# A change to a kernel

A Trainium2 kernel in raw Bass for eight cores. Each change is traced through the code before it is run; then its result is given, and at the end why.

## The inputs

From the reference program:

~~~python
D_MODEL = 1024
BATCH = 4
SEQ = 4096
DEPTH = 1
D_PLE = 256
D_MIX = 2 * D_MODEL
D_SSM = D_MIX // 2
D_CONF = D_MIX - D_SSM
SSM_HEAD_DIM = 64
SSM_HEADS = D_SSM // SSM_HEAD_DIM
SSM_GROUPS = 2
SSM_HPG = SSM_HEADS // SSM_GROUPS
SSM_STATE = 128
SSM_CONV_K = 4
CHUNK = 128
CONF_K = 31
LN_EPS = 1e-5
RMS_EPS = 1e-5
COLS = (D_SSM,
        D_SSM,
        SSM_GROUPS * SSM_STATE,
        SSM_GROUPS * SSM_STATE,
        SSM_HEADS,
        2 * D_CONF,
        D_CONF)
D_IN_PROJ = sum(COLS)
SPLITS = tuple(int(s) for s in np.cumsum(COLS)[:-1])
DEEPNORM_ALPHA = (2.0 * DEPTH) ** 0.25
DEEPNORM_BETA = (8.0 * DEPTH) ** -0.25
def setup_inputs(seed: int = 0) -> dict:
    key = jax.random.key(seed)
    ks = jax.random.split(key, 26)
    nrm = jax.random.normal
    f32 = jnp.float32
    x = nrm(ks[0], (BATCH, SEQ, D_MODEL), f32)
    p = nrm(ks[1], (DEPTH, BATCH, SEQ, D_PLE), f32)
    ln_emb_g = 1.0 + 0.02 * nrm(ks[2], (D_MODEL,), f32)
    ln_emb_b = 0.02 * nrm(ks[3], (D_MODEL,), f32)
    w_in = nrm(ks[4], (DEPTH, D_MODEL, D_IN_PROJ), f32) * D_MODEL ** -0.5
    d_xbc = D_SSM + 2 * SSM_GROUPS * SSM_STATE
    ssm_conv_w = nrm(ks[5], (DEPTH, SSM_CONV_K, d_xbc), f32) * SSM_CONV_K ** -0.5
    ssm_conv_b = 0.02 * nrm(ks[6], (DEPTH, d_xbc), f32)
    dt0 = jnp.exp(jax.random.uniform(ks[7], (DEPTH, SSM_HEADS), f32, np.log(1e-3), np.log(1e-1)))
    dt_bias = dt0 + jnp.log(-jnp.expm1(-dt0))
    a_log = jnp.log(jax.random.uniform(ks[8], (DEPTH, SSM_HEADS), f32, 1.0, 16.0))
    d_skip = 1.0 + 0.1 * nrm(ks[9], (DEPTH, SSM_HEADS), f32)
    ssm_norm_g = 1.0 + 0.02 * nrm(ks[10], (DEPTH, D_SSM), f32)
    b_glu = 0.02 * nrm(ks[11], (DEPTH, 2 * D_CONF), f32)
    conf_conv_w = nrm(ks[12], (DEPTH, CONF_K, D_CONF), f32) * CONF_K ** -0.5
    conf_conv_b = 0.02 * nrm(ks[13], (DEPTH, D_CONF), f32)
    conf_ln_g = 1.0 + 0.02 * nrm(ks[14], (DEPTH, D_CONF), f32)
    conf_ln_b = 0.02 * nrm(ks[15], (DEPTH, D_CONF), f32)
    w_out = nrm(ks[16], (DEPTH, D_MIX, D_MODEL), f32) * (DEEPNORM_BETA * (2.0 / (D_MIX + D_MODEL)) ** 0.5)
    b_out = 0.02 * nrm(ks[17], (DEPTH, D_MODEL), f32)
    ln1_g = 1.0 + 0.02 * nrm(ks[18], (DEPTH, D_MODEL), f32)
    ln1_b = 0.02 * nrm(ks[19], (DEPTH, D_MODEL), f32)
    w_ple_gate = nrm(ks[20], (DEPTH, D_MODEL, D_MODEL), f32) * D_MODEL ** -0.5
    w_ple_proj = nrm(ks[21], (DEPTH, D_PLE, D_MODEL), f32) * (DEEPNORM_BETA * (2.0 / (D_PLE + D_MODEL)) ** 0.5)
    ln2_g = 1.0 + 0.02 * nrm(ks[22], (DEPTH, D_MODEL), f32)
    ln2_b = 0.02 * nrm(ks[23], (DEPTH, D_MODEL), f32)
    return {"x": x, "p": p, "ln_emb_g": ln_emb_g, "ln_emb_b": ln_emb_b, "w_in": w_in,
            "ssm_conv_w": ssm_conv_w, "ssm_conv_b": ssm_conv_b, "dt_bias": dt_bias,
            "a_log": a_log, "d_skip": d_skip, "ssm_norm_g": ssm_norm_g, "b_glu": b_glu,
            "conf_conv_w": conf_conv_w, "conf_conv_b": conf_conv_b, "conf_ln_g": conf_ln_g,
            "conf_ln_b": conf_ln_b, "w_out": w_out, "b_out": b_out, "ln1_g": ln1_g,
            "ln1_b": ln1_b, "w_ple_gate": w_ple_gate, "w_ple_proj": w_ple_proj,
            "ln2_g": ln2_g, "ln2_b": ln2_b}
~~~

## The kernel

This version passes the check below. Parts that the changes do not touch are left out, as marked.

~~~python
import numpy as np
from contextlib import ExitStack
import concourse.bass as bass
import concourse.mybir as mybir
from concourse.bass_utils import run_bass_kernel_spmd
F32 = mybir.dt.float32
BF16 = mybir.dt.bfloat16
I32 = mybir.dt.int32
AF = mybir.ActivationFunctionType
ALU = mybir.AluOpType
D_MODEL = 1024
SEQ = 4096
# ... lines 13 to 17 left out
LN_EPS = 1e-5
# ... lines 19 to 27 left out
    def mark(self, ins):
        ins.then_inc(self.sem, 1)
        self.n += 1
    def wait(self, eng):
        if self.n > 0:
            eng.wait_ge(self.sem, self.n)
def seed_rsqrt(e, ve, y, n):
    return e.tensor_scalar(out=y[:, 0:n].bitcast(I32), in0=ve[:, 0:n].bitcast(I32), scalar1=-0.5, scalar2=MAGIC, op0=ALU.mult,
                           op1=ALU.add)
def newton(e, tk, ve, y, tb, n):
    for it in range(2):
        tk.mark(e.tensor_tensor(out=tb[:, 0:n], in0=y[:, 0:n], in1=y[:, 0:n], op=ALU.mult))
        tk.wait(e)
        tk.mark(e.tensor_tensor(out=tb[:, 0:n], in0=tb[:, 0:n], in1=ve[:, 0:n], op=ALU.mult))
        tk.wait(e)
        tk.mark(e.tensor_scalar(out=tb[:, 0:n], in0=tb[:, 0:n], scalar1=-0.5, scalar2=1.5, op0=ALU.mult, op1=ALU.add))
        tk.wait(e)
        last = e.tensor_tensor(out=y[:, 0:n], in0=y[:, 0:n], in1=tb[:, 0:n], op=ALU.mult)
        if it == 0:
            tk.mark(last)
            tk.wait(e)
    return last
def newton_stt(e, tk, ve, y, tb, n):
    for it in range(2):
        tk.mark(e.tensor_tensor(out=tb[:, 0:n], in0=y[:, 0:n], in1=y[:, 0:n], op=ALU.mult))
        tk.wait(e)
        tk.mark(e.scalar_tensor_tensor(out=tb[:, 0:n], in0=tb[:, 0:n], scalar=-0.5, in1=ve[:, 0:n], op0=ALU.mult, op1=ALU.mult))
        tk.wait(e)
        last = e.scalar_tensor_tensor(out=y[:, 0:n], in0=tb[:, 0:n], scalar=1.5, in1=y[:, 0:n], op0=ALU.add, op1=ALU.mult)
        if it == 0:
            tk.mark(last)
            tk.wait(e)
    return last
class Shared:
    pass
def newsem(nc, sems, name):
    sems.append(nc.alloc_semaphore(name=name))
# ... lines 65 to 68 left out
def sb(nc, st, name, shape, dt, side=None):
    if side is None:
        return st.enter_context(nc.sbuf_tensor(name if name.endswith("_s") else name + "_s", list(shape), dt))
    return st.enter_context(nc.sbuf_tensor(name if name.endswith("_s") else name + "_s", list(shape), dt, side=side))
def hilo_rows(e, tk, dst, f1, hf, c0, n):
    tk.mark(e.tensor_copy(out=dst[0:1, c0:c0 + n], in_=f1[0:1, 0:n]))
    tk.mark(e.tensor_copy(out=dst[32:33, c0:c0 + n], in_=f1[32:33, 0:n]))
    tk.wait(e)
    tk.mark(e.tensor_copy(out=hf[32:33, 0:n], in_=dst[32:33, c0:c0 + n]))
    tk.wait(e)
    return e.tensor_tensor(out=dst[32:33, c0:c0 + n], in0=f1[32:33, 0:n], in1=hf[32:33, 0:n], op=ALU.subtract)
def phase_ssd(nc, g):
    st = ExitStack()
# ... lines 82 to 96 left out
    xn = [sb(nc, st, f"xn{j}", [128, 2, 1024], BF16) for j in range(2)]
    bst = [sb(nc, st, f"bst{j}", [128, 2, 6], F32) for j in range(2)]
    mv = [sb(nc, st, f"mv{j}", [128, 2, 2], F32) for j in range(3)]
# ... lines 100 to 106 stand in the diff
    xdt = [sb(nc, st, f"xdt{j}", [128, 1024], BF16) for j in range(2)]
    xdd = [sb(nc, st, f"xdd{j}", [128, 1024], BF16) for j in range(2)]
    B_tm = [sb(nc, st, f"B_tm{j}", [128, 256], BF16) for j in range(2)]
    cbm = [sb(nc, st, f"cbm{j}", [128, 256], F32) for j in range(2)]
    R = [sb(nc, st, f"R{j}", [51, 2048], BF16) for j in range(2)]
# ... lines 112 to 133 left out
    uh = dead[:, 2048:2304].rearrange("p (i f t) -> p i f t", i=8, f=4)
    sgh = dead[:, 2304:2368].bitcast(F32)
    def N(name):
        return newsem(nc, sems, "A_" + name)
    const_ld, xin_ld = N("const_ld"), [N(f"xin_ld{j}") for j in range(6)]
    wx_ld, wb_ld, wc_ld, wdt_ld, wz_ld = [N(f"wx_ld{j}") for j in range(4)], N("wb_ld"), N("wc_ld"), N("wdt_ld"), N("wz_ld")
    ident, konst, dg4, dDk, rk, abc_ok, dh_ok = N("ident"), N("konst"), N("dg4"), N("dDk"), N("rk"), N("abc_ok"), N("dh_ok")
    st_ok, rs_ok, xn_ok, lnT, hT_ok, hal_cp = N("st_ok"), N("rs_ok"), N("xn_ok"), N("lnT"), N("hT_ok"), N("hal_cp")
    pj, raw_ok, conv, xc_ok, zd, gz_ok = N("pj"), N("raw_ok"), N("conv"), N("xc_ok"), N("zd"), N("gz_ok")
    dtr, v_ok, e_ok, adt_ok, cum, exi_ok, ex_ok = N("dtr"), N("v_ok"), N("e_ok"), N("adt_ok"), N("cum"), N("exi_ok"), N("ex_ok")
    dec_ok, wpre_ok, chl, chl_ok = N("dec_ok"), N("wpre_ok"), N("chl"), N("chl_ok")
    t3_ok, t3_st, L_ld, R_ld = N("t3_ok"), N("t3_st"), N("L_ld"), [N("R_ld0"), N("R_ld1")]
    xT, bT, xdt_ok, xdd_ok, btm_ok, cbm_ok = N("xT"), N("bT"), N("xdt_ok"), N("xdd_ok"), N("btm_ok"), N("cbm_ok")
    seg, lq_ok, mt_ok, yoff, yo_ev, yd, yt_ok = N("seg"), N("lq_ok"), N("mt_ok"), N("yoff"), N("yo_ev"), N("yd"), N("yt_ok")
    snew, sdec, sadd, sbf_ok = N("snew"), N("sdec"), N("sadd"), N("sbf_ok")
    ytg, ss_ok, rms_ok, yn_ok, ynT, ys_ok, ys_st = N("ytg"), N("ss_ok"), N("rms_ok"), N("yn_ok"), N("ynT"), N("ys_ok"), [N("ys_st0"), N("ys_st1")]
    yn_last = N("yn_last")
    gb, ga, hb, sg_ok, s1_ok, u_ok, u_st = N("gb"), N("ga"), N("hb"), N("sg_ok"), N("s1_ok"), N("u_ok"), [N("u_st0"), N("u_st1")]
    sgh_ok, uh_ok, uh_st = N("sgh_ok"), N("uh_ok"), N("uh_st")
    tkd, tkp, tka = Tick(N("dve_chain")), Tick(N("pool_chain")), Tick(N("act_chain"))
    NCONST = 7
    hal_at = {}
    def n0(q):
        return 10 * q if q <= 4 else 40 + 12 * (q - 4)
    T_AT = {1: 2, 3: 3, 5: 4, 7: 5, 9: 6, 11: 7, 14: 8, 17: 9, 20: 10, 23: 11, 30: 12, 33: 13, 40: 14, 43: 15}
# ... lines 159 to 163 left out
    def XC(q):
        return x_g if q == 2 else x_c[(q + 1) % 2] if q >= 3 else x_c[q]
# ... lines 166 to 173 left out
    def sp(e):
# ... lines 175 to 178 left out
        def load_R(c):
# ... lines 180 to 184 left out
            e.dma_start(out=R[c % 2][48:51, :].rearrange("r (h l) -> r h l", h=16),
# ... lines 186 to 199 left out
            e.dma_start(out=g.YS_d[:, :, mi * 128:(mi + 1) * 128], in_=ysT[c % 2][:, :, :]).then_inc(ys_st[c % 2], 16)
        def store_u(i):
            e.wait_ge(u_ok, i + 1)
# ... lines 203 to 208 stand in the diff
            load_x(i)
        load_L(4)
        load_R(16)
        load_R(17)
        for s in range(5, 9):
            for h in range(2):
# ... lines 215 to 220 left out
                if c0 >= 18:
                    store_ys(c0 - 2)
                    store_ys(c0 - 1)
# ... lines 224 to 233 stand in the diff
            e.wait_ge(ys_st[j], 16 * 8)
            e.wait_ge(u_st[j], 16 * 4)
        e.wait_ge(uh_st, 16 * 8)
    def pool(e):
        tkp.mark(e.memset(g.identf[:, :], 0.0))
        tkp.wait(e)
        tkp.mark(e.affine_select(out=g.identf[:, :], in_=g.identf[:, :], pattern=[[-1, 128]], compare_op=ALU.not_equal,
                                 fill=1.0, base=0, channel_multiplier=1))
        for j in range(4):
# ... lines 243 to 249 left out
        def ln_chain(r):
            e.wait_ge(st_ok, 2 * r + 2)
            y = g.rstd[:, 2 * r:2 * r + 2]
            m = mv[r % 3]
            tkp.mark(e.tensor_scalar_add(out=lve[:, :], in0=m[:, :, 1], scalar1=LN_EPS))
            tkp.mark(e.tensor_scalar_mul(out=lnm[:, :], in0=m[:, :, 0], scalar1=-1.0))
            tkp.wait(e)
            tkp.mark(seed_rsqrt(e, lve, y, 2))
            tkp.wait(e)
            tkp.mark(newton(e, tkp, lve, y, ltb, 2))
            tkp.wait(e)
            e.tensor_tensor(out=g.nmr[:, 2 * r:2 * r + 2], in0=lnm[:, :], in1=y, op=ALU.mult).then_inc(rs_ok, 1)
            e.wait_ge(rs_ok, r + 1)
# ... lines 263 to 302 left out
        e.tensor_scalar(out=NEGM[:, :, :], in0=U[:, :].unsqueeze(1).to_broadcast([128, 4, 128]), scalar1=30000.0, scalar2=-30000.0,
                        op0=ALU.mult, op1=ALU.add).then_inc(rk, 1)
        for j in range(2):
            tkp.mark(e.memset(R[j][:, :], 0.0))
            tkp.mark(e.memset(L[j][:, :, :], 1.0))
            for r in range(3):
                tkp.wait(e)
                ins = e.affine_select(out=R[j][:, :].rearrange("p (h l) -> p h l", h=16),
                                      in_=R[j][:, :].rearrange("p (h l) -> p h l", h=16), pattern=[[-1, 16], [0, 128]],
# ... lines 312 to 320 left out
        for s in range(5, 9):
            if s == 5:
                e.dma_start(out=g.taps[:, :, :], in_=g.c31s_d[:, :, :]).then_inc(g.tap_ld, 16)
                for t_, d_ in ((g.bga, g.bga_d), (g.bgb, g.bgb_d)):
                    e.dma_start(out=t_[:, :], in_=d_[:, :]).then_inc(g.tap_ld, 16)
                d32 = dfm32[:, :]
                tkp.mark(e.tensor_tensor(out=d32, in0=g.identf[:, 0:32], in1=g.identf[:, 32:64], op=ALU.add))
                tkp.wait(e)
                tkp.mark(e.tensor_tensor(out=d32, in0=d32, in1=g.identf[:, 64:96], op=ALU.add))
                tkp.wait(e)
                tkp.mark(e.tensor_tensor(out=d32, in0=d32, in1=g.identf[:, 96:128], op=ALU.add))
# ... lines 332 to 336 left out
            for h in range(2):
# ... lines 338 to 375 left out
                tkp.mark(e.tensor_scalar(out=rve[:, :], in0=ss[pr % 2][:, :], scalar1=1.0 / 512.0, scalar2=RMS_EPS,
                                         op0=ALU.mult, op1=ALU.add))
                tkp.wait(e)
                tkp.mark(seed_rsqrt(e, rve, y, 4))
                tkp.wait(e)
                newton(e, tkp, rve, y, rtb, 4).then_inc(rms_ok, 1)
# ... lines 382 to 393 left out
    def dve(e):
        def stats(i):
            e.wait_ge(xin_ld[i % 6], 16 * (i // 6 + 1))
            if i >= 6:
                e.wait_ge(rs_ok, i // 2 - 2)
            if i >= 2:
                e.wait_ge(st_ok, i - 1)
            for c in range(2):
                tkd.mark(e.bn_stats(out=bst[i % 2][:, c, :], in_=big[:, i % 6, c * 512:(c + 1) * 512]))
            tkd.wait(e)
            e.bn_aggr(out=mv[(i // 2) % 3][:, i % 2, :], in_=bst[i % 2][:, :, :]).then_inc(st_ok, 1)
        def hT_evac(r):
# ... lines 406 to 413 left out
            for k in range(8):
                ins = e.tensor_scalar(out=g.hT[:, q % 4, k, (r % 2) * 256:(r % 2) * 256 + 256].rearrange("p (a t) -> p a t", a=2),
                                      in0=src[:, :, k, :], scalar1=g.g0fm[:, k:k + 1], scalar2=g.b0fm[:, k:k + 1],
                                      op0=ALU.mult, op1=ALU.add)
# ... lines 418 to 439 left out
        def soft_a(src, n, c0):
            k = n // 16
            tkd.wait(e)
            tkd.mark(e.tensor_tensor(out=v3(v_[:, 0:n], k), in0=v3(src, k), in1=dtb[:, :].unsqueeze(1).to_broadcast([128, k, 16]),
                                     op=ALU.add))
# ... lines 445 to 496 left out
        def dt_b(q):
            e.wait_ge(e_ok, q - 2)
            if q >= 6:
                e.wait_ge(yd, 2 * 4 * (q - 5))
# ... lines 501 to 508 left out
        def xdt_ev(c):
            mi, q = c - 16, c // 4
            e.wait_ge(xT, c + 1)
            if mi >= 2:
                e.wait_ge(xdd_ok, min(c - 1, 31))
                e.wait_ge(yd, 2 * (mi - 1))
# ... lines 515 to 525 left out
        def mt(c, qq):
# ... lines 527 to 529 left out
            if qq == 0:
                e.wait_ge(cbm_ok, mi + 1)
                if mi >= 2:
                    e.wait_ge(yd, 2 * (mi - 1))
# ... lines 534 to 549 left out
        def yd_add(c):
            mi = c - 16
            for gg in range(2):
                e.wait_ge(yd, 2 * mi + gg + 1)
                e.wait_ge(yo_ev, 2 * mi + gg + 1)
                sl = slice(gg * 512, (gg + 1) * 512)
                e.tensor_tensor(out=yt[c % 2][:, sl], in0=yt[c % 2][:, sl], in1=g.PS[6 + gg][:, :],
                                op=ALU.add).then_inc(yt_ok, 1)
        def s_add(c):
            mi = c - 16
            e.wait_ge(sdec, mi + 1)
            for gg in range(2):
                e.wait_ge(snew, 32 + 2 * mi + gg + 1)
                sl = slice(gg * 512, (gg + 1) * 512)
                e.tensor_tensor(out=S[:, sl], in0=S[:, sl], in1=g.PS[4 + gg][:, :], op=ALU.add).then_inc(sadd, 1)
        def glu(i):
# ... lines 566 to 573 left out
            if i >= 2:
                e.wait_ge(u_st[i % 2], 16 * (i // 2))
            e.scalar_tensor_tensor(out=u_fm[i % 2], in0=g.PS[1][:, :].rearrange("p (t f) -> p f t", f=4), scalar=g.bga[:, i:i + 1],
                                   in1=sgA.rearrange("p (t f) -> p f t", f=4), op0=ALU.add, op1=ALU.mult).then_inc(u_ok, 1)
        def halo_glu(i):
            e.wait_ge(sgh_ok, i + 1)
            if i > 0:
                e.wait_ge(uh_ok, i)
# ... lines 582 to 586 left out
            e.tensor_scalar_mul(out=uh[:, i, :, :], in0=sgh.rearrange("p (t f) -> p f t", f=4),
                                scalar1=g.flag[:, 0:1]).then_inc(uh_ok, 1)
# ... lines 589 to 594 left out
        tkd.mark(e.tensor_copy(out=dhi_b[:, :], in_=dfm[:, :]))
# ... lines 596 to 600 left out
        tkd.mark(e.tensor_scalar_mul(out=abc[:, :], in0=abc[:, :], scalar1=-1.0))
# ... lines 602 to 714 left out
        tkd.mark(e.tensor_scalar(out=rve[:, :], in0=ss[1][:, :], scalar1=1.0 / 512.0, scalar2=RMS_EPS, op0=ALU.mult, op1=ALU.add))
# ... lines 716 to 718 left out
        newton_stt(e, tkd, rve, y, rtb, 4).then_inc(rms_ok, 1)
# ... lines 720 to 727 left out
    def act(e):
        def xn_ev(r):
            for i in (2 * r, 2 * r + 1):
                e.wait_ge(rs_ok, r + 1)
# ... lines 732 to 748 left out
        def silu(n):
            q, m = tile_of(n)
            e.wait_ge(conv, n + 1)
            if q >= 3:
                if q < 6:
                    e.wait_ge(bT, (4, 8, 16)[q - 3])
                else:
                    e.wait_ge(yd, 2 * 4 * (q - 5))
# ... lines 757 to 765 left out
        def btm(c):
# ... lines 767 to 769 left out
            e.activation(out=B_tm[c % 2][:, :], in_=g.psb(3)[:, 0:256], func=AF.Copy).then_inc(btm_ok, 1)
# ... lines 771 to 817 left out
        def tanh_h(i):
            e.wait_ge(hb, i + 1)
            e.activation(out=g.PS[3][:, 384:416], in_=g.PS[3][:, 384:416], func=AF.Tanh, bias=g.bgb[:, i:i + 1],
                         scale=0.5).then_inc(sgh_ok, 1)
        e.dma_start(out=c4w[:, :, :], in_=g.c4w_d[:, :, :]).then_inc(const_ld, 16)
        for t_, d_ in ((g.g0fm, g.g0fm_d), (g.b0fm, g.b0fm_d), (c4b, g.c4b_d), (abc, g.alog_d), (dtb, g.dtb_d), (dfm, g.dfm_d),
                       (g.flag, g.flag_d)):
            e.dma_start(out=t_[:, :], in_=d_[:, :]).then_inc(const_ld, 16)
# ... lines 826 to 917 left out
    def pe(e):
# ... lines 919 to 992 left out
        def chunk_T(c):
# ... lines 994 to 1005 left out
            if c == 30:
                e.wait_ge(uh_ok, 3)
# ... lines 1008 to 1044 left out
        def y_diag(c):
# ... lines 1046 to 1053 left out
            for gg in range(2):
# ... lines 1055 to 1064 left out
                ins.then_inc(yd, 1)
# ... lines 1066 to 1073 left out
        def yn_T(c):
# ... lines 1075 to 1082 left out
            for ct in range(8):
                ins = e.transpose(out=g.psb(2)[:, ct * 128:(ct + 1) * 128], in_=yn[c % 2][:, ct * 128:(ct + 1) * 128],
# ... lines 1085 to 1092 left out
        def glu(i):
# ... lines 1094 to 1102 left out
            for bank, W, sem in ((0, g.W1, gb), (1, g.W2, ga)):
                if bank == 1 and i > 0:
                    e.wait_ge(u_ok, i)
                for k in range(8):
                    ins = e.matmul(g.PS[bank][:, :], lhsT=W[:, k, i * 128:(i + 1) * 128], rhs=g.hT[:, 0, k, :], start=(k == 0), stop=(k == 7))
                ins.then_inc(sem, 1)
            if i > 0:
                e.wait_ge(uh_ok, i)
# ... lines 1111 to 1260 left out
def phase_conf(nc, g):
    st = ExitStack()
    sems = []
    Wb, Wa = g.W1, g.W2
# ... lines 1265 to 1271 stand in the diff
    sg = sb(nc, st, "sg", [128, 512], F32)
# ... lines 1273 to 1289 stand in the diff
    def tokens(q, psi):
        return g.hT[:, q, :, :].rearrange("p k (t f) -> p k f t", f=4)[:, :, psi, :]
    def sp(e):
        def store_u(qq, i):
            P = 8 * (qq - 1) + i
            e.wait_ge(u_ok, P + 1)
# ... lines 1296 to 1316 stand in the diff
            load_u(q + 1, 1)
    def w31_part(e, blk):
        e.tensor_tensor(out=W31[:, blk, :, :, :],
# ... lines 1320 to 1329 stand in the diff
            e.tensor_tensor(out=x[:, :], in0=x[:, :], in1=CL[:, :], op=ALU.add).then_inc(nb_ok, 1)
        for q in range(4):
            if q == 3:
# ... lines 1333 to 1335 left out
                    e.dma_start(out=W[:, :, :].rearrange("p a b -> p (a b)").rearrange("p (k n) -> p k n", k=16),
                                in_=g.w_out[:, j * 512:(j + 1) * 512].rearrange("(k p) n -> p k n", p=128)).then_inc(g.wo_ld[j], 16)
# ... lines 1338 to 1348 stand in the diff
            e.wait_ge(sg_ok, P + 1)
            if P > 0:
                e.wait_ge(u_ok, P)
            tkd.mark(e.tensor_scalar_add(out=sg[:, :], in0=g.PS[2 * (P % 2)][:, :], scalar1=1.0))
            tkd.wait(e)
            e.wait_ge(ga, P + 1)
            if P >= 2:
                e.wait_ge(u_st[P % 2], 16 * (P // 2))
            e.scalar_tensor_tensor(out=u_fm[P % 2][:, :, :], in0=g.PS[2 * (P % 2) + 1][:, :].rearrange("p (t f) -> p f t", f=4),
                                   scalar=bga[:, i:i + 1], in1=sg[:, :].rearrange("p (t f) -> p f t", f=4), op0=ALU.add,
                                   op1=ALU.mult).then_inc(u_ok, 1)
        def conv_ev(q, gI):
            G = 8 * q + gI
            e.wait_ge(cv, G + 1)
            if q > 0 and gI == 0:
                e.wait_ge(nr_ok, 4 * q)
            e.tensor_tensor(out=cvo[:, :, gI * 128:(gI + 1) * 128].rearrange("p s (b c) -> p b s c", c=32),
# ... lines 1366 to 1383 stand in the diff
            tkd.mark(e.tensor_scalar_add(out=ve[:, :], in0=mv[:, :, 1], scalar1=LN_EPS))
# ... lines 1385 to 1391 stand in the diff
        def gam(n):
            e.wait_ge(nr_ok, n + 1)
            e.tensor_tensor(out=nn[n % 2][:, :], in0=nn[n % 2][:, :], in1=CG[:, :], op=ALU.mult).then_inc(ng_ok, 1)
# ... lines 1395 to 1398 left out
        def part(gI):
            for blk in range(4 * gI, 4 * gI + 4):
                w31_part(e, blk)
        part(0)
        for i in range(4):
            glu(1, i)
            for gI in (2 * i, 2 * i + 1):
# ... lines 1406 to 1428 stand in the diff
            e.wait_ge(gb, P + 1)
            e.activation(out=g.PS[2 * (P % 2)][:, :], in_=g.PS[2 * (P % 2)][:, :], func=AF.Tanh, bias=bgb[:, i:i + 1],
                         scale=0.5).then_inc(sg_ok, 1)
        def norm(n):
            q, psi = n // 4, n % 4
            e.wait_ge(rs_ok, q + 1)
            if n >= 2:
                e.wait_ge(y_ok, n - 1)
            e.activation(out=nn[n % 2][:, :], in_=cvo[:, 3 - psi, :], func=AF.Identity, bias=ln[:, psi:psi + 1],
                         scale=lr[:, psi:psi + 1]).then_inc(nr_ok, 1)
        def silu_g(n, h):
            e.wait_ge(gt, 2 * n + h + 1)
            if n >= 2 and h == 0:
                e.wait_ge(yT, n - 1)
            e.activation(out=gy[n % 2][:, h * 512:(h + 1) * 512], in_=g.PS[6][:, :], func=AF.Silu).then_inc(g_ok, 1)
        def silu_n(n):
            e.wait_ge(nb_ok, n + 1)
            e.activation(out=nn[n % 2][:, :], in_=nn[n % 2][:, :], func=AF.Silu).then_inc(ns_ok, 1)
        def yc_ev(n):
            q, psi = n // 4, n % 4
            e.wait_ge(yT, n + 1)
            e.activation(out=tokens(q, psi), in_=g.psb(7)[:, :].rearrange("p (a b) -> p a b", a=8), func=AF.Copy).then_inc(yc_ok, 1)
        for q in range(4):
            for i in range(4):
                if q < 3:
# ... lines 1454 to 1472 stand in the diff
            if first and P >= 2:
                e.wait_ge(u_ok, P - 1)
            for k in range(8):
                ins = e.matmul(g.PS[bank][:, :], lhsT=W[:, k, i * 128:(i + 1) * 128], rhs=g.hT[:, qq, k, :], start=(k == 0), stop=(k == 7))
            ins.then_inc(sem, 1)
        def glu_b(qq, i):
            half(qq, i, Wb, 2 * (i % 2), True, gb)
        def glu_a(qq, i):
            half(qq, i, Wa, 2 * (i % 2) + 1, False, ga)
        def conv(q, gI):
            G = 8 * q + gI
            if gI % 4 == 0:
                e.wait_ge(ut_ld[gI // 4], 64 * (q + 1))
            if G >= 2:
                e.wait_ge(cv_ok, G - 1)
            if q == 0:
                e.wait_ge(w31_d, 4 * gI + 5)
            for b in range(4):
                blk = 4 * gI + b
                o = b * 128
                for j in range(8, 0, -1):
                    e.matmul(g.PS[4 + G % 2][:, o:o + 128], lhsT=ut[:, blk, j:j + 128],
                             rhs=W31[:, blk, j - 1, :, :].rearrange("p a b -> p (a b)"), start=(j == 8), stop=False)
                ins = e.matmul(g.PS[4 + G % 2][:, o:o + 128].rearrange("p (c s) -> p c s", s=4)[:, :, 2:4], lhsT=ut[:, blk, 0:128],
                               rhs=W0[:, blk, :, :].rearrange("p a b -> p (a b)"), start=False, stop=True)
            ins.then_inc(cv, 1)
        def gate(n, h):
            q, psi = n // 4, n % 4
# ... lines 1501 to 1504 left out
            x = tokens(q, psi)
# ... lines 1506 to 1508 left out
        def y_T(n):
            e.wait_ge(y_ok, n + 1)
            if n > 0:
                e.wait_ge(yc_ok, n)
            for k in range(8):
                ins = e.transpose(out=g.psb(7)[:, k * 128:(k + 1) * 128], in_=gy[n % 2][:, k * 128:(k + 1) * 128], identity=g.identb[:, :])
            ins.then_inc(yT, 1)
# ... lines 1516 to 1546 left out
def phase_out(nc, g):
    NP = NCH // 2
    st = ExitStack()
# ... lines 1550 to 1559 left out
    h1 = [sb(nc, st, f"h1{j}", [128, 1024], F32) for j in range(6)]
    h1b = [sb(nc, st, f"h1b{j}", [128, 1024], BF16) for j in range(2)]
    h1T = [sb(nc, st, f"h1T{j}", [128, 8, 128], BF16) for j in range(2)]
# ... lines 1563 to 1569 stand in the diff
                "n": [sb(nc, st, f"{n}n{j}", [128, 2], F32) for j in range(2)]}
    l1, l2 = lnset("l1"), lnset("l2")
    f1, f2, hf = h1[0], h1[1], h1[2]
    def N(name):
        return newsem(nc, sems, "C_" + name)
    const_ld, row_ld, g0_ld, x_ld, ys_ld = N("const_ld"), N("row_ld"), N("g0_ld"), [N(f"x_ld{j}") for j in range(6)], [N("ys_ld0"), N("ys_ld1")]
    wo_ld, wg_ld, wp_ld, p_ld = g.wo_ld, [N(f"wg_ld{j}") for j in range(2)], N("wp_ld"), N("p_ld")
    kon_p, kon_d, wsc = N("kon_p"), N("kon_d"), N("wsc")
    t0_ok, g0_ok, op, r_ok = N("t0_ok"), N("g0_ok"), N("op"), N("r_ok")
    rs1, n1_ok, g1_ok, b1_ok, hb_ok, hT, h1_ok = N("rs1"), N("n1_ok"), N("g1_ok"), N("b1_ok"), N("hb_ok"), N("hT"), N("h1_ok")
    gt, pl, sg_ok, ra, rb = N("gt"), N("pl"), N("sg_ok"), N("ra"), N("rb")
    rs2, o_ok, og, ob, out_st = N("rs2"), N("o_ok"), N("og"), N("ob"), [N(f"out_st{j}") for j in range(6)]
    g1_d, b1_d, og_d, ob_d = N("g1_d"), N("b1_d"), N("og_d"), N("ob_d")
    tkd = Tick(N("dve_chain"))
    def sp(e):
        def load_x(m):
            if m >= 6:
                e.wait_ge(n1_ok, m - 5)
# ... lines 1588 to 1598 left out
        for t_, d_ in ((f1[0:33, :], g.b0row_d), (f2[0:33, :], g.boutrow_d), (ngfm[:, :], g.ngfm_d)):
            e.dma_start(out=t_, in_=d_[:, :]).then_inc(row_ld, 16)
# ... lines 1601 to 1604 left out
        for t_, d_ in ((G1, g.g1bc_d), (B1, g.b1bc_d), (G2, g.g2bc_d), (B2, g.b2bc_d)):
            e.dma_start(out=t_[:, :], in_=d_[:, :]).then_inc(const_ld, 16)
# ... lines 1607 to 1618 left out
    def pool(e):
# ... lines 1620 to 1632 left out
        def scale_out(m):
            o = h1[m % 6]
            e.wait_ge(o_ok, m + 1)
            e.tensor_tensor(out=o[:, :], in0=o[:, :], in1=G2[:, :], op=ALU.mult).then_inc(og, 1)
            e.wait_ge(og, m + 1)
            e.tensor_tensor(out=o[:, :], in0=o[:, :], in1=B2[:, :], op=ALU.add).then_inc(ob, 1)
        def affine1(m):
            x = h1[m % 6]
            e.wait_ge(n1_ok, m + 1)
            e.tensor_tensor(out=x[:, :], in0=x[:, :], in1=G1[:, :], op=ALU.mult).then_inc(g1_ok, 1)
            e.wait_ge(g1_ok, m + 1 if m < NCH - 2 else m)
            e.tensor_tensor(out=x[:, :], in0=x[:, :], in1=B1[:, :], op=ALU.add).then_inc(b1_ok, 1)
# ... lines 1645 to 1659 left out
    def dve(e):
        def stats(x, s, m):
            tkd.wait(e)
            for c in range(2):
# ... lines 1664 to 1681 stand in the diff
            e.wait_ge(g0_ok, m + 1)
            e.tensor_tensor(out=xr[m % 6][:, sl], in0=xr[m % 6][:, sl], in1=g.PS[(2 * m + nb) % 3][:, :], op=ALU.add).then_inc(r_ok, 1)
        def stats1(m):
            e.wait_ge(r_ok, 2 * m + 2)
            stats(xr[m % 6], l1, m)
        def hT_ev(m):
# ... lines 1688 to 1690 left out
            e.tensor_copy(out=h1T[m % 2][:, :, :], in_=g.psb(3)[:, :].rearrange("p (a b) -> p a b", a=8)).then_inc(h1_ok, 1)
        def r2a(m, nb):
            e.wait_ge(sg_ok, 2 * m + nb + 1)
            e.wait_ge(pl, 2 * m + nb + 1)
            e.tensor_tensor(out=g.PS[6 + nb][:, :], in0=g.PS[6 + nb][:, :], in1=sg[nb][:, :], op=ALU.mult).then_inc(ra, 1)
        def r2b(m):
            for nb in range(2):
                sl = slice(nb * 512, (nb + 1) * 512)
                e.wait_ge(ra, 2 * m + nb + 1)
                if nb == 0:
                    e.wait_ge(hb_ok, m + 1)
                e.scalar_tensor_tensor(out=h1[m % 6][:, sl], in0=h1[m % 6][:, sl], scalar=ALPHA, in1=g.PS[6 + nb][:, :], op0=ALU.mult,
                                       op1=ALU.add).then_inc(rb, 1)
            e.wait_ge(rb, 2 * m + 2)
            stats(h1[m % 6], l2, m)
        def affine(m, count, first, a, b, sem_a, sem_b):
# ... lines 1707 to 1710 left out
            e.tensor_tensor(out=x[:, :], in0=x[:, :], in1=b[:, :], op=ALU.add).then_inc(sem_b, 1)
        e.wait_ge(row_ld, 48)
        e.wait_ge(kon_p, 2)
        tkd.mark(e.scalar_tensor_tensor(out=f1[0:33, :], in0=f1[0:33, :], scalar=ALPHA, in1=f2[0:33, :], op0=ALU.mult, op1=ALU.add))
# ... lines 1715 to 1724 left out
        for t in range(NP + 1):
# ... lines 1726 to 1734 left out
                r_add(b, 0)
            if t >= 1:
                hT_ev(q)
# ... lines 1738 to 1744 stand in the diff
                r2b(p)
            if t >= 1:
# ... lines 1747 to 1753 stand in the diff
        affine(NCH - 1, o_ok, NCH, G2, B2, og_d, ob_d)
    def act(e):
        def t0(m):
# ... lines 1757 to 1760 left out
        def n1(m):
            t = m // 2
            e.wait_ge(rs1, t + 1)
# ... lines 1764 to 1767 left out
            e.activation(out=h1[m % 6][:, :], in_=xr[m % 6][:, :], func=AF.Identity, bias=l1["n"][t % 2][:, m % 2:m % 2 + 1],
                         scale=l1["r"][t % 2][:, m % 2:m % 2 + 1]).then_inc(n1_ok, 1)
# ... lines 1770 to 1779 left out
        def o(m):
            t = m // 2
            e.wait_ge(rs2, t + 1)
            e.activation(out=h1[m % 6][:, :], in_=h1[m % 6][:, :], func=AF.Identity, bias=l2["n"][t % 2][:, m % 2:m % 2 + 1],
                         scale=l2["r"][t % 2][:, m % 2:m % 2 + 1]).then_inc(o_ok, 1)
        def sig(m, nb):
            e.wait_ge(gt, 2 * m + nb + 1)
            if m > 0:
                e.wait_ge(ra, 2 * (m - 1) + nb + 1)
            e.activation(out=sg[nb][:, :], in_=g.PS[4 + nb][:, :], func=AF.Sigmoid).then_inc(sg_ok, 1)
# ... lines 1790 to 1810 left out
    def pe(e):
        def out_mm(m, nb):
            n = 2 * m + nb
            t = m // 2
            if n < 2:
                e.wait_ge(wo_ld[nb], 16)
# ... lines 1817 to 1819 left out
            for kt in range(8):
                e.matmul(bk[:, :], lhsT=g.hT[:, m // 4, kt, (m % 4) * 128:(m % 4 + 1) * 128], rhs=Wo[nb][:, 8 + kt, :], start=(kt == 0),
                         stop=False)
            if nb == 0 and m % 2 == 0:
                e.wait_ge(ys_ld[t % 2], 16 * (t // 2 + 1))
            if n < 2:
                e.wait_ge(wsc, 8 * (nb + 1))
            for kt in range(8):
                e.matmul(bk[:, :], lhsT=ys[t % 2][:, kt, (m % 2) * 128:(m % 2 + 1) * 128], rhs=Wo[nb][:, kt, :], start=False, stop=False)
            if n == 0:
                e.wait_ge(kon_d, 1)
                e.wait_ge(kon_p, 1)
            e.matmul(bk[:, :], lhsT=g.ones33[:, :], rhs=B0rows[:, nb * 512:(nb + 1) * 512], start=False, stop=True).then_inc(op, 1)
        def h_T(m):
# ... lines 1834 to 1839 stand in the diff
        def gate(m, nb):
            if m == 0:
                e.wait_ge(wg_ld[nb], 16)
            if nb == 0:
                e.wait_ge(h1_ok, m + 1)
            if m > 0:
                e.wait_ge(sg_ok, 2 * (m - 1) + nb + 1)
            for k in range(8):
                ins = e.matmul(g.PS[4 + nb][:, :], lhsT=h1T[m % 2][:, k, :], rhs=Wg[nb][:, k, :], start=(k == 0), stop=(k == 7))
            ins.then_inc(gt, 1)
        def ple(m, nb):
            if m == 0:
                e.wait_ge(wp_ld, 16)
# ... lines 1853 to 1858 stand in the diff
            ins.then_inc(pl, 1)
        for t in range(NP + 1):
# ... lines 1861 to 1884 left out
def build():
    nc = bass.Bass("TRN2", target_bir_lowering=False)
    g = Shared()
    def din(name, shape):
        return nc.dram_tensor(name, list(shape), F32, kind="ExternalInput").ap()
# ... lines 1890 to 1904 left out
    g.cbbc_d, g.cgbc_d, g.clbc_d = din("cbbc", [128, 1024]), din("cgbc", [128, 1024]), din("clbc", [128, 1024])
# ... lines 1906 to 1910 left out
    g.U_d = nc.dram_tensor("U_dram", [4, 1024, 520], BF16, kind="Internal").ap()
    with ExitStack() as st:
        g.st = st
        g.PSt = st.enter_context(nc.psum_tensor("bank", [128, 8, 512], F32))
        g.PS = [g.PSt[:, i, :] for i in range(8)]
        def psb(i):
            return g.PSt[:, i, :].bitcast(BF16)
        g.psb = psb
        R = "right"
        g.identf = sb(nc, st, "identf", [128, 128], F32, R)
        g.identb = sb(nc, st, "identb", [128, 128], BF16, R)
        g.ones33 = sb(nc, st, "ones33", [33, 128], BF16, R)
        g.flag = sb(nc, st, "flag_s", [128, 1], F32, R)
        g.g0fm = sb(nc, st, "g0fm_s", [128, 8], F32, R)
        g.b0fm = sb(nc, st, "b0fm_s", [128, 8], F32, R)
        g.rstd = sb(nc, st, "rstd", [128, 32], F32, R)
        g.nmr = sb(nc, st, "nmr", [128, 32], F32, R)
        g.hTh = sb(nc, st, "hTh", [128, 8, 32], BF16, R)
# ... lines 1929 to 1934 stand in the diff
        g.tap_ld, g.d32_ok = nc.alloc_semaphore(name="tap_ld"), nc.alloc_semaphore(name="d32_ok")
        g.wb_ld = [nc.alloc_semaphore(name=f"wglub_ld{j}") for j in range(2)]
        g.wa_ld = [nc.alloc_semaphore(name=f"wglua_ld{j}") for j in range(2)]
        g.wo_ld = [nc.alloc_semaphore(name=f"wo_ld{j}") for j in range(2)]
# ... lines 1939 to 2009 left out
~~~

## The check

Each version is built for the chip and then run in the instruction-level simulator with its race detector on. The run must end, and the outputs must be finite and agree with the reference within bounds. A version can fail by a data race, a semaphore race, a deadlock, NaN or inf, wrong values, a read of memory that it has not written, or a refusal by the build. The simulator fills memory that was never written with NaN and refuses most reads of bytes that still belong to an earlier tile. The race detector takes semaphore waits and drains, with what follows from them, as order. Queue order serves between TensorE's matmuls and transposes, except in the row-tile case below; on another engine it does not order a compute instruction's write after an earlier compute instruction's read, whatever the distance. It also counts as data races, when nothing orders them, two engines on one PSUM bank and 32-partition quadrant, reads included; two matmuls from different row tiles of one tiling mode into one bank and quadrant; and two Pool instructions in which different Q7 cores both read or both write the same 16 partitions, the cores being counted from each operand's start partition. A wait on an engine's compute instruction covers its earlier compute instructions. Most reads of SBUF or PSUM bytes last written under another tensor's name are refused, padding included.

## Change 1, to the kernel above

~~~diff
--- before.py
+++ after.py
@@ -100,7 +100,7 @@
     lve, ltb, lnm = (sb(nc, st, "lve", [128, 2], F32), sb(nc, st, "ltb", [128, 2], F32), sb(nc, st, "lnm", [128, 2], F32))
     raw = [sb(nc, st, f"raw{j}", [128, 515], BF16) for j in range(3)]
     hal = [sb(nc, st, f"hal{j}", [128, 12, 3], BF16) for j in range(2)]
-    x_c = [sb(nc, st, f"x_c{j}", [128, 12, 512], BF16) for j in range(2)]
+    x_c = [sb(nc, st, "x_c0", [128, 12, 512], BF16), g.xq]
     gzb = sb(nc, st, "gz", [128, 6, 1024], BF16)
     gz = [gzb[:, j, :] for j in range(6)]
     x_g = gzb[:, :, :].rearrange("p a b -> p (a b)").rearrange("p (m t) -> p m t", m=12)
@@ -203,6 +203,14 @@
             e.dma_start(out=g.U_d[:, i * 128:(i + 1) * 128, 8:136].rearrange("f c t -> c f t"), in_=u_fm[i % 2]).then_inc(u_st[i % 2], 16)
             e.wait_ge(uh_ok, i + 1)
             e.dma_start(out=g.U_d[:, i * 128:(i + 1) * 128, 0:8].rearrange("f c t -> c f t"), in_=uh[:, i, :, :]).then_inc(uh_st, 16)
+        def load_u(h):
+            e.wait_ge(yd, 24)
+            for j in range(2):
+                e.wait_ge(u_st[j], 32 * (h + 1))
+            e.wait_ge(uh_st, 64 * (h + 1))
+            for f in range(4):
+                e.dma_start(out=g.ut[f * 32:(f + 1) * 32, 16 * h:16 * h + 16, :],
+                            in_=g.U_d[f, h * 512:(h + 1) * 512, 0:136].rearrange("(b c) t -> c b t", c=32)).then_inc(g.ut_ld[h], 16)
         for i in range(4):
             load_x(i)
         for i in range(4, 32):
@@ -224,10 +232,13 @@
                 if s == 8:
                     for i in range(3 * h + 1, 5 * h + 3):
                         store_u(i)
+                        if i == 4:
+                            load_u(0)
                 if h == 1 and s < 8:
                     load_L(s)
                     load_R(c0 + 2)
                     load_R(c0 + 3)
+        load_u(1)
         store_ys(30)
         store_ys(31)
         for j in range(2):
@@ -1265,7 +1276,7 @@
     Wcg = sb(nc, st, "Wcg", [128, 8, 1024], BF16)
     W31 = sb(nc, st, "W31", [128, 32, 8, 32, 4], BF16)
     W0 = sb(nc, st, "W0", [128, 32, 32, 2], BF16)
-    ut = sb(nc, st, "ut", [128, 32, 136], BF16)
+    ut = g.ut
     cvo = sb(nc, st, "cvo", [128, 4, 1024], F32)
     nn = [sb(nc, st, f"nn{j}", [128, 1024], F32) for j in range(2)]
     u_fm = [sb(nc, st, f"u_fm{j}", [128, 4, 128], BF16) for j in range(2)]
@@ -1273,17 +1284,17 @@
     gy = [sb(nc, st, f"gy{j}", [128, 1024], BF16) for j in range(2)]
     CB, CG, CL = (sb(nc, st, n, [128, 1024], F32) for n in ("CB", "CG", "CL"))
     bga, bgb = g.bga, g.bgb
-    bst = [sb(nc, st, f"bstB{j}", [128, 2, 6], F32) for j in range(2)]
+    bst = [sb(nc, st, f"bstB{j}", [128, 2, 6], F32) for j in range(4)]
     mv = sb(nc, st, "mvB", [128, 4, 2], F32)
     ve, tb = sb(nc, st, "veB", [128, 4], F32), sb(nc, st, "tbB", [128, 4], F32)
     lr, ln = sb(nc, st, "lrB", [128, 4], F32), sb(nc, st, "lnB", [128, 4], F32)
     def N(name):
         return newsem(nc, sems, "B_" + name)
-    bc_ld = N("bc_ld")
+    cb_ld, bc_ld = N("cb_ld"), N("bc_ld")
     wg_ld = [N(f"wg_ld{j}") for j in range(2)]
     w31_d = N("w31_d")
     gb, ga, sg_ok, u_ok, u_st = N("gb"), N("ga"), N("sg_ok"), N("u_ok"), [N("u_st0"), N("u_st1")]
-    ut_ld, cv, cv_ok, rs_ok, nr_ok = [N("ut_ld0"), N("ut_ld1")], N("cv"), N("cv_ok"), N("rs_ok"), N("nr_ok")
+    ut_ld, cv, cv_ok, rs_ok, nr_ok = g.ut_ld, N("cv"), N("cv_ok"), N("rs_ok"), N("nr_ok")
     ng_ok, nb_ok, ns_ok, y_ok, yT, yc_ok = N("ng_ok"), N("nb_ok"), N("ns_ok"), N("y_ok"), N("yT"), N("yc_ok")
     gt, g_ok = N("gt"), N("g_ok")
     tkd, tkp, tka = Tick(N("dve_chain")), Tick(N("pool_chain")), Tick(N("act_chain"))
@@ -1296,21 +1307,20 @@
             e.dma_start(out=g.U_d[:, i * 128:(i + 1) * 128, 8 + 128 * qq:136 + 128 * qq].rearrange("f c t -> c f t"),
                         in_=u_fm[P % 2][:, :, :]).then_inc(u_st[P % 2], 16)
         def load_u(qq, h):
-            if qq > 0:
-                for j in range(2):
-                    e.wait_ge(u_st[j], 16 * (4 * (qq - 1) + 2 * h + 2))
-                e.wait_ge(cv, 8 * (qq - 1) + 4 * h + 4)
+            for j in range(2):
+                e.wait_ge(u_st[j], 16 * (4 * (qq - 1) + 2 * h + 2))
+            e.wait_ge(cv, 8 * (qq - 1) + 4 * h + 4)
             for f in range(4):
                 e.dma_start(out=ut[f * 32:(f + 1) * 32, 16 * h:16 * h + 16, :],
                             in_=g.U_d[f, h * 512:(h + 1) * 512, 128 * qq:128 * qq + 136].rearrange("(b c) t -> c b t", c=32)
                             ).then_inc(ut_ld[h], 16)
-        load_u(0, 0)
-        load_u(0, 1)
-        for t_, d_ in ((CB, g.cbbc_d), (CG, g.cgbc_d), (CL, g.clbc_d)):
-            e.dma_start(out=t_[:, :], in_=d_[:, :]).then_inc(bc_ld, 16)
+        e.dma_start(out=CB[:, :], in_=g.cbbc_d[:, :]).then_inc(cb_ld, 16)
         for q in range(3):
             for i in range(4):
                 store_u(q + 1, i)
+                if q == 0 and i == 0:
+                    for t_, d_ in ((CG, g.cgbc_d), (CL, g.clbc_d)):
+                        e.dma_start(out=t_[:, :], in_=d_[:, :]).then_inc(bc_ld, 16)
             load_u(q + 1, 0)
             for i in range(4, 8):
                 store_u(q + 1, i)
@@ -1320,10 +1330,11 @@
                         in0=g.taps[:, blk, 4:36].rearrange("p (j s) -> p j s", s=4).unsqueeze(2).to_broadcast([128, 8, 32, 4]),
                         in1=g.d32x[:, :, :].unsqueeze(1).to_broadcast([128, 8, 32, 4]), op=ALU.mult).then_inc(w31_d, 1)
     def pool(e):
+        e.wait_ge(cv, 1)
         for j in range(2):
             e.dma_start(out=Wcg[:, :, j * 512:(j + 1) * 512],
                         in_=g.w_in[:, 4624 + j * 512:5136 + j * 512].rearrange("(k p) n -> p k n", p=128)).then_inc(wg_ld[j], 16)
-        e.wait_ge(bc_ld, 48)
+        e.wait_ge(bc_ld, 32)
         def beta(n):
             x = nn[n % 2]
             e.wait_ge(ng_ok, n + 1)
@@ -1338,11 +1349,11 @@
             beta(4 * q)
             for psi in range(4):
                 n = 4 * q + psi
-                if psi < 3:
-                    beta(n + 1)
                 e.wait_ge(ns_ok, n + 1)
                 e.wait_ge(g_ok, 2 * n + 2)
                 e.tensor_tensor(out=gy[n % 2][:, :], in0=gy[n % 2][:, :], in1=nn[n % 2][:, :], op=ALU.mult).then_inc(y_ok, 1)
+                if psi < 3:
+                    beta(n + 1)
     def dve(e):
         def glu(qq, i):
             P = 8 * (qq - 1) + i
@@ -1366,18 +1377,21 @@
                             in0=g.PS[4 + G % 2][:, :].rearrange("p (b c s) -> p b s c", b=4, s=4),
                             in1=CB[:, gI * 128:(gI + 1) * 128].rearrange("p (b c) -> p b c", c=32).unsqueeze(2).to_broadcast([128, 4, 4, 32]),
                             op=ALU.add).then_inc(cv_ok, 1)
-        def stats(q):
-            e.wait_ge(cv_ok, 8 * (q + 1))
+        def half_stats(q, psi, c):
+            e.wait_ge(cv_ok, 8 * q + 4 * c + 4)
             if q > 0:
                 e.wait_ge(rs_ok, q)
+            tkd.mark(e.bn_stats(out=bst[psi][:, c, :], in_=cvo[:, 3 - psi, c * 512:(c + 1) * 512]))
+        def conv_stats(q, gI):
+            conv_ev(q, gI)
+            if gI >= 4:
+                half_stats(q, gI - 4, 0)
+        def stats(q):
             for psi in range(4):
-                sp_ = 3 - psi
-                if psi >= 2:
-                    tkd.wait(e)
-                for c in range(2):
-                    tkd.mark(e.bn_stats(out=bst[psi % 2][:, c, :], in_=cvo[:, sp_, c * 512:(c + 1) * 512]))
-                tkd.wait(e)
-                tkd.mark(e.bn_aggr(out=mv[:, psi, :], in_=bst[psi % 2][:, :, :]))
+                half_stats(q, psi, 1)
+            tkd.wait(e)
+            for psi in range(4):
+                tkd.mark(e.bn_aggr(out=mv[:, psi, :], in_=bst[psi][:, :, :]))
             tkd.wait(e)
             if q > 0:
                 e.wait_ge(nr_ok, 4 * q)
@@ -1385,7 +1399,7 @@
             tkd.wait(e)
             tkd.mark(seed_rsqrt(e, ve, lr, 4))
             tkd.wait(e)
-            tkd.mark(newton(e, tkd, ve, lr, tb, 4))
+            tkd.mark(newton_stt(e, tkd, ve, lr, tb, 4))
             tkd.wait(e)
             e.scalar_tensor_tensor(out=ln[:, :], in0=mv[:, :, 0], scalar=-1.0, in1=lr[:, :], op0=ALU.mult,
                                    op1=ALU.mult).then_inc(rs_ok, 1)
@@ -1406,23 +1420,28 @@
                 if gI < 7:
                     part(gI + 1)
                 if gI == 0:
-                    e.wait_ge(bc_ld, 48)
-                conv_ev(0, gI)
+                    e.wait_ge(cb_ld, 16)
+                conv_stats(0, gI)
         for q in range(4):
             if q > 0:
                 for i in range(4):
-                    conv_ev(q, 2 * i)
+                    conv_stats(q, 2 * i)
                     if q < 3:
                         glu(q + 1, i)
-                    conv_ev(q, 2 * i + 1)
+                    conv_stats(q, 2 * i + 1)
             stats(q)
-            gam(4 * q)
             for i in range(4):
                 n = 4 * q + i
                 if q < 3:
                     glu(q + 1, 4 + i)
-                if i < 3:
-                    gam(n + 1)
+                if n == 0:
+                    e.wait_ge(bc_ld, 32)
+                gam(n)
+                if q == 3 and i > 0:
+                    e.wait_ge(yT, n)
+                    e.tensor_copy(out=tokens(q, i - 1), in_=g.psb(7)[:, :].rearrange("p (a b) -> p a b", a=8)).then_inc(yc_ok, 1)
+        e.wait_ge(yT, 16)
+        e.tensor_copy(out=tokens(3, 3), in_=g.psb(7)[:, :].rearrange("p (a b) -> p a b", a=8)).then_inc(yc_ok, 1)
     def act(e):
         def sig_b(qq, i):
             P = 8 * (qq - 1) + i
@@ -1454,19 +1473,18 @@
                     sig_b(q + 1, i)
                 if q > 0 and i == 0:
                     yc_ev(4 * q - 1)
-            norm(4 * q)
             for i in range(4):
                 n = 4 * q + i
                 if q < 3:
                     sig_b(q + 1, 4 + i)
                 silu_g(n, 0)
-                silu_n(n)
+                if i > 0:
+                    silu_n(n - 1)
                 silu_g(n, 1)
-                if i < 3:
-                    norm(n + 1)
-                if i > 0:
+                norm(n)
+                if i > 0 and q < 3:
                     yc_ev(n - 1)
-        yc_ev(15)
+            silu_n(4 * q + 3)
     def pe(e):
         def half(qq, i, W, bank, first, sem):
             P = 8 * (qq - 1) + i
@@ -1563,7 +1581,7 @@
     sg = [sb(nc, st, f"sgC{j}", [128, 512], F32) for j in range(2)]
     bst = [sb(nc, st, f"bstC{j}", [128, 2, 6], F32) for j in range(2)]
     def lnset(n):
-        return {"mv": [sb(nc, st, f"{n}mv{j}", [128, 2, 2], F32) for j in range(2)], "ve": sb(nc, st, n + "ve", [128, 2], F32),
+        return {"mv": [sb(nc, st, f"{n}mv{j}", [128, 2, 2], F32) for j in range(2)],
                 "tb": sb(nc, st, n + "tb", [128, 2], F32),
                 "nm": sb(nc, st, n + "nm", [128, 2], F32),
                 "r": [sb(nc, st, f"{n}r{j}", [128, 2], F32) for j in range(2)],
@@ -1664,18 +1682,28 @@
                 tkd.mark(e.bn_stats(out=bst[m % 2][:, c, :], in_=x[:, c * 512:(c + 1) * 512]))
             tkd.wait(e)
             tkd.mark(e.bn_aggr(out=s["mv"][(m // 2) % 2][:, m % 2, :], in_=bst[m % 2][:, :, :]))
-        def chain(s, t, normed, done):
-            y, n, mv = s["r"][t % 2], s["n"][t % 2], s["mv"][t % 2]
+        def chain(s, t, normed, done, bank):
+            y, n, mv = s["r"][t % 2][:, :], s["n"][t % 2], s["mv"][t % 2]
+            ve, yp = (g.PS[bank][:, 2 * j:2 * j + 2] for j in range(2))
+            tb = s["tb"][:, :]
             if t >= 2:
                 e.wait_ge(normed, 2 * (t - 1))
             tkd.wait(e)
-            tkd.mark(e.tensor_scalar_add(out=s["ve"][:, :], in0=mv[:, :, 1], scalar1=LN_EPS))
-            tkd.wait(e)
-            tkd.mark(seed_rsqrt(e, s["ve"], y, 2))
-            tkd.wait(e)
-            tkd.mark(newton_stt(e, tkd, s["ve"], y, s["tb"], 2))
-            tkd.wait(e)
-            e.scalar_tensor_tensor(out=n[:, :], in0=mv[:, :, 0], scalar=-1.0, in1=y[:, :], op0=ALU.mult, op1=ALU.mult).then_inc(done, 1)
+            tkd.mark(e.tensor_scalar_add(out=ve, in0=mv[:, :, 1], scalar1=LN_EPS))
+            tkd.wait(e)
+            tkd.mark(seed_rsqrt(e, ve, y, 2))
+            for it in range(2):
+                tkd.wait(e)
+                tkd.mark(e.tensor_copy(out=yp, in_=y))
+                tkd.wait(e)
+                tkd.mark(e.tensor_tensor(out=tb, in0=y, in1=yp, op=ALU.mult))
+                tkd.wait(e)
+                tkd.mark(e.scalar_tensor_tensor(out=tb, in0=tb, scalar=-0.5, in1=ve, op0=ALU.mult, op1=ALU.mult))
+                tkd.wait(e)
+                tkd.mark(e.scalar_tensor_tensor(out=y if it == 0 else yp, in0=tb, scalar=1.5, in1=yp, op0=ALU.add, op1=ALU.mult))
+            tkd.wait(e)
+            tkd.mark(e.tensor_copy(out=y, in_=yp))
+            e.scalar_tensor_tensor(out=n[:, :], in0=mv[:, :, 0], scalar=-1.0, in1=yp, op0=ALU.mult, op1=ALU.mult).then_inc(done, 1)
         def r_add(m, nb):
             sl = slice(nb * 512, (nb + 1) * 512)
             e.wait_ge(op, 2 * m + nb + 1)
@@ -1738,7 +1766,7 @@
             if t < NP:
                 r_add(b, 1)
                 stats1(b)
-                chain(l1, t, n1_ok, rs1)
+                chain(l1, t, n1_ok, rs1, 3)
             if t >= 1:
                 r2a(p, 0)
                 r2a(p, 1)
@@ -1747,7 +1775,7 @@
                 r2a(q, 0)
                 r2a(q, 1)
                 r2b(q)
-                chain(l2, t - 1, o_ok, rs2)
+                chain(l2, t - 1, o_ok, rs2, 7)
             if t == NP - 1:
                 e.wait_ge(const_ld, 64)
                 affine(a, n1_ok, a + 1, G1, B1, g1_d, b1_d)
@@ -1834,6 +1862,8 @@
             e.wait_ge(hb_ok, m + 1)
             if m > 0:
                 e.wait_ge(h1_ok, m)
+            if m % 2 == 0:
+                e.wait_ge(rs1, m // 2 + 1)
             for k in range(8):
                 ins = e.transpose(out=g.psb(3)[:, k * 128:(k + 1) * 128], in_=h1b[m % 2][:, k * 128:(k + 1) * 128], identity=g.identb[:, :])
             ins.then_inc(hT, 1)
@@ -1853,6 +1883,8 @@
                 e.wait_ge(p_ld, 16)
             else:
                 e.wait_ge(rb, 2 * (m - 1) + nb + 1)
+                if nb == 1 and m % 2 == 0:
+                    e.wait_ge(rs2, m // 2)
             for k in range(2):
                 ins = e.matmul(g.PS[6 + nb][:, :], lhsT=pT[:, k, m * 128:(m + 1) * 128], rhs=Wp[:, k, nb * 512:(nb + 1) * 512],
                                start=(k == 0), stop=(k == 1))
@@ -1929,6 +1961,9 @@
         g.hT = sb(nc, st, "hT", [128, 4, 8, 512], BF16, R)
         g.W1 = sb(nc, st, "W1", [128, 8, 1024], BF16, R)
         g.W2 = sb(nc, st, "W2", [128, 8, 1024], BF16, R)
+        g.xq = sb(nc, st, "xq", [128, 12, 512], BF16, R)
+        g.ut = g.xq[:, :, :].rearrange("p a b -> p (a b)")[:, 0:4352].rearrange("p (b t) -> p b t", b=32)
+        g.ut_ld = [nc.alloc_semaphore(name=f"ut_ld{j}") for j in range(2)]
         g.taps = sb(nc, st, "taps", [128, 32, 36], BF16, R)
         g.d32x = sb(nc, st, "d32x", [128, 32, 4], BF16, R)
         g.bga, g.bgb = sb(nc, st, "bga", [128, 8], F32, R), sb(nc, st, "bgb", [128, 8], F32, R)
~~~

### Trace

1. The hunks, in order.
   - `x_c[1]` becomes `g.xq`, and `g.ut` is a view of the same tensor.
   - Phase A gains `load_u(h)`, on `yd`, `u_st`, `uh_st` and `g.ut_ld`. It is called after `store_u(4)` and after the loop.
   - Phase B takes `ut` and `ut_ld` from `g`. `bst` grows to 4 and `cb_ld` is split from `bc_ld`. The Pool engine waits `cv`, and `beta` moves. Statistics are split in halves, and `newton_stt` replaces `newton`. ACT's `norm`, `silu_n` and `yc_ev` move, and DVE takes `yc_ev` for q=3.
   - Phase C drops `ve`. `chain` works in PSUM bank 3 or 7. `h_T` waits `rs1` and `ple` waits `rs2`.
   - `build` adds `xq`, `ut` and `ut_ld`.

2. Is `xq` free when `load_u(0)` writes it? `XC` gives `x_c[1]` to q=1, 4 and 6. Block 6 is chunks 24 to 27, and `yd` rises by 2 per chunk from 16, so chunk 27 ends at 24. `silu` frees the block q-2 by `2 * 4 * (q - 5)`, which for q=8 would be 24: the same count. q=7 uses `x_c[0]`. The load is also issued only after `u_ok` 5, so PE has run four GLU tiles by then. The placement of `yoff` on PE is left out. The printed name is one tensor, `xq`, so no foreign-name read arises. The view needs 32*136 = 4352 elements of 6144.

3. Which stores precede `load_u(0)`? `range(3 * h + 1, 5 * h + 3)` gives 1, 2 for h=0 and 4..7 for h=1. Tiles 0 and 3 must be stored in lines 215 to 220, left out; the final waits of four per `u_st` slot and eight on `uh_st` require them. `load_u(0)` follows `store_u(4)`, so stores 0 to 4 have been issued.

4. Wait `u_st[j] >= 32`. Slot 1 has stores 1 and 3, 32 in all: exact. Slot 0 has 0, 2 and 4, 48 possible. Can store 4 fill in for store 2? DVE's `glu(4)` executes `e.wait_ge(u_st[i % 2], 16 * (i // 2))`, that is `u_st[0] >= 32`, before it raises `u_ok` to 5. `store_u(4)` waits `u_ok` 5, so stores 0 and 2 had landed before store 4 was issued. That wait has a single meaning.

5. Wait `uh_st >= 64`. Each `store_u` ends with `...uh[:, i, :, :]).then_inc(uh_st, 16)`. Five such DMAs (0 to 4) are issued before the wait, 80 increments possible, and the wait asks for 64. Is store 4 held until stores 0 to 3 have landed, as for `u_st`? Beside `store_u`'s wait on `u_ok`, its printed condition is `e.wait_ge(uh_ok, i + 1)`, which is DVE's `halo_glu(4)`. `uh` has eight slots, one per tile, so `halo_glu` has no slot to recycle; its printed waits are `sgh_ok` and `uh_ok`. Lines 582 to 586 are left out. No printed line waits `uh_st` before the DMA of tile 4.

6. Could completion order close it? The waits on `u_st` show that u stores 0 to 3 landed, not the halo store of tile 3, which is issued after u store 3. The Trainium skill (DMA: Bandwidth & Descriptors) says that completion is not FIFO per issuing engine, and that when two DMAs in flight share a semaphore, the later one's early increments can fill the count. With engine increments 16 per store, `uh_st` can read 64 with some of store 4's sixteen counted and some of store 3's missing. The halo columns `0:8` of rows 384..511 are then read by `load_u(0)` before they have landed. So different increments can meet this wait.

7. `load_u(1)`, after all eight stores: `u_st[j] >= 64` is 4 stores of 16 each and `uh_st >= 128` is 8 of 16. Both are totals. Phase B's remaining `load_u(qq, h)` waits `16 * (4*(qq-1) + 2*h + 2)`. For qq=1, h=0 it follows stores 0..3, two per slot, 32: exact; h=1 gives 64: exact.

8. Phase B constants. `cb_ld` 16 is one DMA, `bc_ld` 32 two. `bc_ld` is issued after `store_u(1,0)`, which needs `u_ok` 1. DVE reaches `glu(1,0)` before any wait on `bc_ld`, so no cycle. Pool's `cv` 1 needs `ut_ld` and `w31_d` 5, and `part(0)` is DVE's.

9. Statistics. For gI=4..7, `half_stats(q, gI-4, 0)` waits `cv_ok` 8q+4, given by gI=3. The second half waits 8q+8. `bst[psi]` is rewritten after `rs_ok` q, which follows `bn_aggr` of q-1. The `tkd.wait` before the aggregates covers all eight marks.

10. ACT order in B: `silu_g(n,0)`, `silu_n(n-1)`, `silu_g(n,1)`, `norm(n)`. `silu_n(n-1)` needs `nb_ok` n: `norm(n-1)`, `gam(n-1)`, `beta(n-1)`, all earlier. `norm(n)` needs `y_ok` n-1, the product of n-2, whose `silu_n(n-2)` is earlier. Would PE put `y_T(n-1)` before `gate(n,0)`? Then `y_ok` n would need `silu_n(n-1)`, which stands behind `silu_g(n,0)`: a cycle. PE's order is in lines 1516 to 1546, left out; no finding is drawn.

11. DVE's copies for q=3 wait `yT` n, and `y_T(12)` waits `yc_ok` 12, given by ACT's `yc_ev(11)`. The increments of the two engines are therefore chained.

12. Phase C `chain`. Each DVE instruction has at most one PSUM tensor input: `yp` or `ve` as in1, `y`, `tb` or `mv` as in0. The PSUM writes are fp32 or into SBUF. Bank 3: DVE has run `hT_ev(q)` before `chain(l1, t)`, and `h_T(2t)` waits `rs1` t+1. Bank 7: `ple(2t, 1)` waits `rs2` t, the end of `chain(l2, t-1)`; DVE reads bank 7 in `r2b(q)` before. `y`'s last copy precedes the instruction that raises `done`, so that wait covers it.

13. Space: A moves 12288 bytes to the right side; B gains 3584 plus 96; C gains 12288. The total cannot be formed from the printed lines.

14. Ranking: the wait `uh_st >= 64` after five issued stores is met on every run, with no printed line ordering the fifth increment after it. It is a semaphore race first, and a DRAM race on `U_d` behind it. The possible cycle of step 10 rests on unseen lines. The forecast is a semaphore race in `load_u(0)`.

Verdict before the run: it fails with a semaphore race (chance of passing: 22 in 100).

### Result

The version was refused by the build.

~~~text
AssertionError: ran out of SBUF while allocating tensor CL_s (dt.float32[128, 1024]); need 4096B, have 3520B (base=143488, top=147008)
  line 1975, in build: phase_conf(nc, g)
  line 1285, in phase_conf: CB, CG, CL = (sb(nc, st, n, [128, 1024], F32) for n in ("CB", "CG", "CL"))
  line 1285, in <genexpr>: CB, CG, CL = (sb(nc, st, n, [128, 1024], F32) for n in ("CB", "CG", "CL"))
  line 71, in sb: return st.enter_context(nc.sbuf_tensor(name if name.endswith("_s") else name + "_s", list(shape), dt))
~~~

## Trying a fix

The message says that CL_s needs 4096 bytes per partition and has 3520, the gap between base 143488 and top 147008. The new right-side line g.xq holds 12 * 512 * 2 = 12288 bytes through every phase, while ut gives back only 32 * 136 * 2 = 8704, so phase_conf loses 3584. CL is 576 short, and four bst tensors, mv, ve, tb, lr and ln still follow. A repair has to free at least about 1000 bytes. The view ut leaves elements 4352 to 6143 of xq idle in this phase; the 2048 bytes of sg fit there, with no buffer given up and nothing in flight on them. Step 5's race on uh_st is mended too: a wait before store_u(4) makes tile 4's increments follow the counted ones.

~~~diff
--- before.py
+++ after.py
@@ -232,4 +232,6 @@
                 if s == 8:
                     for i in range(3 * h + 1, 5 * h + 3):
+                        if i == 4:
+                            e.wait_ge(uh_st, 64)
                         store_u(i)
                         if i == 4:
@@ -1281,5 +1283,5 @@
     nn = [sb(nc, st, f"nn{j}", [128, 1024], F32) for j in range(2)]
     u_fm = [sb(nc, st, f"u_fm{j}", [128, 4, 128], BF16) for j in range(2)]
-    sg = sb(nc, st, "sg", [128, 512], F32)
+    sg = g.xq[:, :, :].rearrange("p a b -> p (a b)")[:, 4352:5376].bitcast(F32)
     gy = [sb(nc, st, f"gy{j}", [128, 1024], BF16) for j in range(2)]
     CB, CG, CL = (sb(nc, st, n, [128, 1024], F32) for n in ("CB", "CG", "CL"))
~~~

With sg in xq the gap before CL becomes 5568 bytes, and 1472 remain for nine small tensors. The view starts at byte 8704 and ends at 10752 of 12288, clear of ut. Stores 0 to 3 give uh_st exactly 64 before tile 4 is issued. The risks left are phase_out, which also loses 12288 bytes and was not yet allocated, the order of PE in phase B, and a reader of xq that yd 24 does not cover. Chance of passing: 66 in 100.

The patched version passed the check.

The pass confirms that both phases after the move fit with `sg` in `xq`; nothing was run on a chip. The patch cures the shortage and keeps the change. The try's "about 1000 bytes" is 864 by the printed shapes (576 + 288), before padding. That `uh_st` stands at 64 before tile 4 rests on left-out lines. The added wait gives up overlap of tile 4's stores with the halo stores before it; no run tested it alone.

## Why change 1 failed

The deciding rule comes from the message: an allocation on the left must end at or below `top`, and a right-side tensor allocated in `build` lowers `top` in every phase. Before the change 7104 B stood free where `CL` is allocated, which left 3008 B after it. For the second fault, read from the printed lines (582 to 586 of `halo_glu` are left out) and not shown by a run, the rule for DMAs that each add 16 to one semaphore is that an increment which a wait did not count must be ordered after the wait or after the increments that it counted.

On a chip. The build refuses this version, so no program exists and nothing reaches a chip.

The trace in hindsight. Step 13 went wrong. It had the growth of phase B right, 3584 plus 96, and closed with "The total cannot be formed from the printed lines". The printed shapes do give a lower bound that decides the case. In `phase_conf`, from `Wcg` through `CL`, they come to 131072 B. The right-side tensors printed in `build`, with `xq`, come to 82308 B before padding. Together that is 213380 B, against about 212,800 B, roughly 224 KiB less the 16 KiB descriptor scratch that the Trainium skill's SBUF page reserves. The excess is over 500 B even before padding. The step's "C gains 12288" also leaves out the two `ve` buffers of 8 B that phase C drops, so the growth there is 12272 B by the shapes; this plays no part in the refusal. Step 12 places `ve` and `yp` only as in1, while `seed_rsqrt` reads `ve` as in0 and the copy into `y` reads `yp` as its input; its finding of at most one PSUM input per instruction still holds. Step 2 counts four GLU tiles before `load_u(0)`, but `u_ok` 5 stands for five, tiles 0 to 4; nothing turns on this.

Step 14 then ranked a run-time fault first, although a build refusal is met before any run.

The race of steps 5 and 6, at `e.wait_ge(uh_st, 64 * (h + 1))` with five halo stores issued, was never reached in the failing version. The patched version waits for `uh_st` 64 before it issues tile 4's stores, so its pass does not show what the detector would have said without that wait.

To carry over. When a change adds or enlarges a tensor that stays allocated across phases, add up every phase's left-side shapes with the right-side ones, in bytes, against the usable partition size before ranking any run-time fault.
